# A change to a kernel

A Trainium2 kernel in Tile. Each change is traced through the code before it is run; then its result is given, and at the end why.

## The inputs

From the reference program:

~~~python
D_MODEL = 1024
BATCH = 1
SEQ = 512
DEPTH = 2
MEM_LEN = 256
BRANCH_WIDTH = D_MODEL // 2
N_BRANCH = 4
RWKV_HEAD_DIM = 64
RWKV_HEADS = BRANCH_WIDTH // RWKV_HEAD_DIM
RWKV_LORA = 64
RWKV_GN_EPS = 64e-5
MLA_NOPE = 64
MLA_ROPE = 32
MLA_V = 64
MLA_HEADS = BRANCH_WIDTH // MLA_V
MLA_Q_LORA = 3 * D_MODEL // 8
MLA_KV_LORA = D_MODEL // 4
ROPE_THETA = 10000.0
Q_BLOCK = 128
CONV_KERNEL = 31
XATTN_HEADS = 4
XATTN_HEAD_DIM = BRANCH_WIDTH // XATTN_HEADS
DEEPNORM_ALPHA = (2.0 * DEPTH) ** 0.25
DEEPNORM_BETA = (8.0 * DEPTH) ** -0.25
LN_EPS = 1e-5
RMS_EPS = 1e-6
MASK_VALUE = -1e30
RWKV_SHIFT_COLS = 3 * BRANCH_WIDTH + 2 * RWKV_LORA
SPLIT_SIZES = (
    RWKV_SHIFT_COLS, BRANCH_WIDTH,
    MLA_Q_LORA, MLA_KV_LORA, MLA_ROPE, BRANCH_WIDTH,
    2 * BRANCH_WIDTH, BRANCH_WIDTH,
    BRANCH_WIDTH, BRANCH_WIDTH,
    N_BRANCH * D_MODEL,
)
SPLIT_POINTS = tuple(int(s) for s in np.cumsum(SPLIT_SIZES)[:-1])
IN_COLS = int(sum(SPLIT_SIZES))
~~~

The reference program's inputs, by name, type and shape:

~~~text
x: float32 [1, 512, 1024]
mem: float32 [1, 256, 1024]
positions: int32 [1, 512]
w_in: float32 [2, 1024, 10016]
b_gate: float32 [2, 4, 1024]
rwkv_mu: float32 [2, 1664]
rwkv_w0: float32 [2, 512]
rwkv_w2: float32 [2, 64, 512]
rwkv_a0: float32 [2, 512]
rwkv_a2: float32 [2, 64, 512]
rwkv_k_k: float32 [2, 512]
rwkv_k_a: float32 [2, 512]
rwkv_r_k: float32 [2, 8, 64]
rwkv_lnx_g: float32 [2, 512]
rwkv_lnx_b: float32 [2, 512]
mla_q_norm: float32 [2, 384]
mla_w_uq: float32 [2, 384, 768]
mla_kv_norm: float32 [2, 256]
mla_w_ukv: float32 [2, 256, 1024]
conv_w: float32 [2, 31, 512]
conv_b: float32 [2, 512]
conv_ln_g: float32 [2, 512]
conv_ln_b: float32 [2, 512]
xattn_w_mem_kv: float32 [2, 1024, 1024]
w_o_branch: float32 [2, 4, 512, 1024]
w_out: float32 [2, 1024, 1024]
ln_g: float32 [2, 1024]
ln_b: float32 [2, 1024]
~~~

## The kernel

This version passes the check below. Parts that the changes do not touch are left out, as marked.

~~~python
import math
from contextlib import ExitStack
import numpy as np
import concourse.bass as bass
import concourse.tile as tile
from concourse import mybir
from concourse._compat import with_exitstack
F32 = mybir.dt.float32
F32R = mybir.dt.float32r
BF16 = mybir.dt.bfloat16
F16 = mybir.dt.float16
I32 = mybir.dt.int32
AF = mybir.ActivationFunctionType
ALU = mybir.AluOpType
AX = mybir.AxisListType
PSUM = bass.MemoryType.PSUM
DRAM = bass.MemoryType.DRAM
LAYERS = 2
SEQ = 512
DM = 1024
U_SLOTS = 32
# ... lines 22 to 28 stand in the diff
SPARE = 1024.0
RECENT = 12000.0
FIRST = 30
ALPHA = (2.0 * LAYERS) ** 0.25
KAPPA = 0.5 * math.exp(-0.5)
GN_EPS = 64e-5
LN_EPS = 1e-5
RMS_EPS = 1e-6
XSCALE = 128.0 ** -0.5
MSCALE = 96.0 ** -0.5
_PARTS = [
# ... lines 40 to 59 left out
class Plan:
    SAME = {"DVE": 125.0, "POOL": 105.0}
    @classmethod
    def lat(cls, a, b):
        if a == b:
            return cls.SAME.get(a, 0.0)
        return 220.0 if b == "PE" else 185.0 if a == "PE" else 130.0 if a else 0.0
    def __init__(self, keep):
        self.keep = keep
        self.clk = {"PE": 0.0, "ACT": 0.0, "DVE": 0.0, "POOL": 0.0, "SP": 0.0}
        self.t = self.wires = 0.0
        self.cut, self.cuts, self.tiled = (128, 128), 0, -1e9
        self.tasks = []
# ... lines 73 to 75 left out
        self.slots = {}
        self.count, self.watch = 0, {}
    def start(self, eng, outs, ins):
        s = self.clk.get(eng, 0.0)
# ... lines 80 to 83 left out
    def end(self, eng, t, outs, ins):
        for n in outs:
            self.done[n] = (t, eng)
        self.count += 1
        for n in outs + ins:
            self.seen[n] = max(t, self.seen.get(n, 0.0))
            if n in self.watch:
                if not self.watch[n][1] and n in outs:
                    self.watch[n][0] = self.count
                self.watch[n][1] = self.count
    def op(self, eng, cost, outs, ins, banks=()):
        t = self.start(eng, outs, ins)
        for b in banks:
            s, e = self.banks.get(b, (0.0, eng))
            if e != eng:
                t = max(t, s + self.lat(e, eng))
        t += cost
        for b in banks:
            self.banks[b] = t, eng
        self.clk[eng] = t
        self.end(eng, t, outs, ins)
# ... lines 105 to 111 stand in the diff
            self.cuts += 1
            self.tiled = self.clk["PE"]
    ISSUE = {"SP": 600.0, "ACT": 600.0, "POOL": 1000.0}
    def dma(self, key, size, outs, ins):
        t = max(self.clk[key], self.start("DMA", [n for n in outs if self.done.get(n, ("", ""))[1] != "DMA"], ins)) + self.ISSUE[key]
        self.clk[key] = t
        self.wires = max(self.wires, t + 650.0) + size / 360.0
        self.end("DMA", self.wires + 900.0, outs, ins)
    def slot(self, key, bufs, name):
        q = self.slots.setdefault(key, [])
        q.append(name)
        if len(q) > bufs:
            self.done[name] = (self.seen.get(q.pop(0), 0.0), "")
    def spawn(self, gen, t=None):
        self.tasks.append([self.t if t is None else t, gen, None])
    def _step(self, task):
        self.t = task[0]
        try:
            cond = next(task[1])
        except StopIteration:
            self.tasks.remove(task)
            return
        task[0], task[2] = self.t, cond
# ... lines 135 to 141 stand in the diff
                if callable(task[2]) and task[2]():
# ... lines 143 to 157 stand in the diff
                try:
                    blocked = next(stream)
                except StopIteration:
                    over = True
            else:
                times = [due[0]] if due is not None else []
# ... lines 164 to 171 stand in the diff
                    raise RuntimeError("nothing can go on")
    def when(self, *aps):
        return max(self.done.get(a.tensor.name, (0.0, ""))[0] for a in aps) + self.lat("", "PE")
    def due(self, *aps):
        self.t = max(self.t, *(self.done.get(a.tensor.name, (0.0, ""))[0] for a in aps))
    def now(self):
        return self.clk["PE"]
def _banks(*aps):
    res = []
    for a in aps:
        if hasattr(a, "tensor") and a.space == bass.MemoryType.PSUM:
            first = a.offset % a.ap[0][0]
            last = first + sum(s * (n - 1) for s, n in a.ap[1:])
            res += [(a.tensor.name, b) for b in range(first // 512, last // 512 + 1)]
# ... lines 186 to 188 left out
class Engine:
    def __init__(self, plan, eng, key):
        self.plan, self.eng, self.key = plan, eng, key
    def __getattr__(self, name):
        f = getattr(self.eng, name)
        def call(*a, **k):
# ... lines 195 to 197 left out
            for d in (o if name in ("activation", "copy") or self.key == "POOL" else i).shape[1:]:
# ... lines 199 to 201 left out
            regs = sum(hasattr(k.get(x), "tensor") for x in ("scale", "bias", "scalar", "scalar1", "scalar2"))
            if self.key == "ACT":
                c = (150 if psum else 115) + 0.83 * n + (150 if regs > 1 else 90 if regs or "accum_out" in k else 0)
            elif self.key == "POOL":
# ... lines 206 to 217 left out
            self.plan.op(self.key, c, outs, [x for x in _names(*args) if x not in outs], _banks(*args))
            return self.plan.keep(f(*a, **k))
        return call
class Space:
    def __init__(self, plan, pool, bufs):
        self.plan, self.pool, self.bufs, self.live = plan, pool, bufs, 0
    def take(self, shape, name, n=1, how="pe"):
        while self.live > self.bufs - n:
            yield lambda: self.live <= self.bufs - n
        self.live += n
        ts = [self.tile(shape, F32, "ps", name + "x" * i) for i in range(n)]
        self.plan.due(*ts)
        yield how
        return ts
    def free(self, n=1):
        self.live -= n
    def tile(self, shape, dt, tag, name, bufs=None):
        t = self.pool.tile(shape, dt, tag=tag, name=name, **({} if bufs is None else {"bufs": bufs}))
        self.plan.slot((id(self.pool), tag), bufs or self.bufs, t.tensor.name)
        return t
class Planned(Exception):
    pass
def places(nc, A):
    log = {}
    scratch = type(nc)("TRN2", target_bir_lowering=False, num_devices=1)
    ins = {n: scratch.dram_tensor(f"plan_{n}", a.shape, a.dtype, kind="ExternalInput").ap() for n, a in A.items()}
# ... lines 244 to 251 left out
    for name, (start, end) in log.items():
        n = max(range(U_SLOTS), key=lambda i: (ends[i] < start, ends[i] < start - APART, ends[i] if ends[i] < start - APART else -ends[i]))
        assert ends[n] < start, (name, start, sum(e >= start for e in ends))
        res[name], ends[n] = n, end
    return res
def trunk_kernel(tc, A, out):
    build(tc, A, out, {}, places(tc.nc, A))
@with_exitstack
def build(ctx: ExitStack, tc: tile.TileContext, A, out, log, slots, dbg=None):
# ... lines 261 to 263 left out
    def MM(o, lhsT, rhs, start, stop, four=False):
        n = 1
        for d in rhs.shape[1:]:
            n *= d
        k, m = lhsT.shape[0], lhsT.shape[-1]
        plan.shape(64 if k <= 64 else 128, 64 if m <= 64 else 128, lhsT.dtype == F16)
        if max(k, m) <= 64:
            c = max(0.42 * n + 1.0, 29.0) if four else max(0.83 * n + 12.0, 59.0)
        elif rhs.dtype != F32 or n < 16:
            c = max(0.4167 * n + 13.0, 109.0) * (2 if rhs.dtype == F32 else 1)
        elif m <= 64:
            c = 0.83 * n + 3.0
        else:
            c = 1.667 * n + 5.0
        plan.op("PE", c, _names(o), _names(lhsT, rhs), _banks(o))
        plan.keep(nc.tensor.matmul(o, lhsT, rhs, start=start, stop=stop))
    def TR(o, i):
        plan.shape(128, 128)
        plan.op("PE", 109.0, _names(o), _names(i), _banks(o))
        plan.keep(nc.tensor.transpose(o, i, ident))
    def DMA(o, i, name=None, key="SP"):
# ... lines 285 to 287 left out
        plan.dma(key, n, [name] if name else _names(o), _names(i))
        plan.keep(nc.sync.dma_start(o, i))
    def pool(bufs, **k):
        return Space(plan, ctx.enter_context(tc.tile_pool(bufs=bufs, **k)), bufs)
    cp = pool(1, name="cp")
    xp = pool(8, name="xp")
    wp = pool(WH, name="wp")
# ... lines 295 to 297 left out
    pp = pool(2, name="pp", space=PSUM)
    pa = pool(2, name="pa", space=PSUM)
    pg = Space(plan, None, 0)
    bank = [None, 0]
    def banks(bufs):
# ... lines 303 to 306 left out
        pg.pool = bank[0].enter_context(tc.tile_pool(name=f"pg{bank[1]}", bufs=bufs, space=PSUM, reuse_waits="tile"))
        pg.bufs = bufs
    banks(4)
    def u(name, cols=512, dt=F32, p=128):
        n = len(log)
        t = up.tile([p, cols], dt, tag=f"u{slots[n]}" if slots else "u", name=name)
        log[n] = plan.watch[t.tensor.name] = [plan.count, 0]
        return t
    def st(name, cols, bufs=8, dt=F32):
        bufs = 6 if cols in (4, 6, 24) else bufs
# ... lines 317 to 330 left out
    ps = pp.tile([128, 512], F32, tag="pp", name="first")
    for _ in range(FIRST):
# ... lines 333 to 344 left out
    def constants():
        DMA(cst, A["cst"])
        t = u("lm32", 128)
        DMA(t, A["lm"])
        once = u("once")
        DMA(once, A["once"])
        pi = cp.tile([128, 4], I32, tag="pos", name="pos")
        DMA(pi, A["pos"])
        def run():
# ... lines 354 to 359 left out
        plan.spawn(run(), plan.done[once.tensor.name][0])
        plan.spawn(rotary(pi, cc("invf")), plan.done[pi.tensor.name][0])
    def params(l):
        prm = cp.tile([128, NP], F32, tag="prm", name=f"prm{l}", bufs=2)
        DMA(prm, A["prm"][l])
        plan.due(prm)
# ... lines 366 to 379 left out
    def rotary(pi, invf):
# ... lines 381 to 391 left out
        for p in (6.0, 0.28125, 15.0 / 8192.0, 27.0 / 2 ** 18, None):
            piece = rest if p is None else p
# ... lines 394 to 401 left out
        angles.append(True)
# ... lines 403 to 406 left out
    def halves(name, t, src):
# ... lines 408 to 410 left out
        lo = u(f"{name}l{t}", 512, F32R)
        V.tensor_tensor(out=lo, in0=src, in1=h.bitcast(F32), op=ALU.subtract)
        return h, lo
    wlive = {"raw": 0, "hl": 0}
    both = set()
    def weights(name, src, parts, last=False, spare=False):
        wlive["raw"] += 1
        cols = sum(parts)
        raw = wp.tile([128, 1024], F32, tag="wr", name=name, bufs=WR)[:, 0:cols]
        DMA(raw, src)
        ws = [[] for _ in parts]
        def run():
            e = 0
            for i, (w, c) in enumerate(zip(ws, parts)):
                if last:
                    h, lo = (u(f"{name}{n}{i}", 512, F32R) for n in "hl")
                else:
# ... lines 428 to 431 left out
                    lo = wp.tile([128, 512], F32R, tag="wl", name=f"{name}l{i}")[:, 0:c]
                yield from split(h, lo, raw[:, e:e + c])
                e += c
                w.extend((h, lo))
                if spare:
                    both.add(lo.tensor.name)
                yield
            wlive["raw"] -= 1
        plan.spawn(run(), plan.done[raw.tensor.name][0])
        return ws
    def free(n=1):
        wlive["hl"] -= n
    def mm3(o, lh, ll, rh, rl, first, last):
        MM(o, lh, rl, start=first, stop=False)
        MM(o, lh, rh, start=False, stop=False)
        MM(o, ll, rh, start=False, stop=last)
    def part(xs, k):
        while len(xs) <= k:
            yield lambda: len(xs) > k
        if plan.when(*xs[k][1:]) > plan.now():
            yield plan.when(*xs[k][1:])
    spares = {}
    def narrow_low(w):
        if len(w) == 2 and w[1].tensor.name in both and plan.now() - plan.tiled < RECENT:
            both.remove(w[1].tensor.name)
# ... lines 457 to 459 left out
    def project(get, xs, name, cols=512):
        yield from part(xs, 0)
        ps = pp.tile([128, cols], F32, tag="pp", name="ps_" + name)
        spare, first = None, True
        for k in range(8):
            if k % 4 == 0:
                h, lo = yield from get()
                spare = spares.pop(lo.tensor.name, None)
            c = slice(128 * (k % 4), 128 * (k % 4) + 128)
            yield from part(xs, k)
            ops = [(h[:, c], xs[k][1]), (h[:, c], xs[k][0])]
            if k % 4 or spare is None:
                ops.append((lo[:, c], xs[k][0]))
            if spare is not None:
                if plan.cut != (128, 128) and plan.when(spare) <= plan.now():
                    ops.insert(0, (spare, xs[k - k % 4][2]))
                    spare = None
                elif k % 4 == 3:
                    ops.append((lo[:, 0:128], xs[k - 3][0]))
                    spare = None
            for n, (a, b) in enumerate(ops):
                MM(ps, a, b, start=first, stop=k == 7 and n == len(ops) - 1)
                first = False
            if k % 4 == 3:
                free()
# ... lines 485 to 487 left out
    def wide(get, ps, lhs, wait=None):
        for k in range(8):
            h, lo = yield from get()
            if wait:
                yield from wait(k)
            for b in range(len(ps)):
                xh, xl = lhs(k, b)
                mm3(ps[b], xh, xl, h, lo, k == 0, k == 7)
                if b % 2 and (k < 7 or b < 3):
                    yield
            free()
    def narrow(get, cols, blocks, name, lhs, after):
        wb = []
        for b in range(blocks):
            ps = pp.tile([128, cols], F32, tag="pp", name=f"{name}{b}")
            for k in range(8):
                if len(wb) <= k // 2:
                    wb.append((yield from get()))
                h, lo = wb[k // 2]
                c = slice(cols * (k % 2), cols * (k % 2) + cols)
                xh, xl = lhs(k, b)
                mm3(ps, xh, xl, h[:, c], lo[:, c], k == 0, k == 7)
                if b == blocks - 1 and k % 2:
                    free()
                if k in (1, 3, 5):
                    yield
            yield from after(b, ps)
# ... lines 515 to 522 left out
    HALF = [slice(0, 64), slice(64, 128)]
    X = [[] for _ in range(LAYERS + 1)]
    PRM = [None] * LAYERS
    closed = [False] * LAYERS
    MEM = [None] * LAYERS
    TOK = [A["xtok"]] + [None] * LAYERS
# ... lines 529 to 534 left out
    def memory_items(l):
        ms = []
        res = {}
        def load(pool):
            raws = []
            for i in range(4):
                raws.append(u(f"mr{i}_{l}"))
                DMA(raws[i], A["memT"][:, 512 * i:512 * i + 512])
            hl = [[pool(f"mem{n}{i}_{l}") for n in "hl"] for i in range(4)]
            for x in "kv":
                res[x] = [[u(f"{x}m{n}{i}_{l}", 512, F32R) for n in "hl"] for i in range(2)]
            for i, (h, lo) in enumerate(hl):
                plan.due(raws[i])
                yield
                yield from split(h, lo, raws[i])
                for b in range(2):
                    c = slice(256 * b, 256 * b + 256)
                    ms.append((h[:, c], lo[:, c]))
        def keep(x, i, b, ps):
            h, lo = (y[:, 256 * b:256 * b + 256] for y in res[x][i])
            return split(h, lo, ps)
        def keys(h):
            def run(get):
                ps = yield from project(get, ms, f"mk{h}_{l}", 256)
                yield from keep("k", h // 2, h % 2, ps)
                yield
            return run
        def vpart(b):
            def after(i, ps):
                yield from keep("v", i, b, ps)
                if b == i == 1:
                    MEM[l] = (res["k"], res["v"])
                yield
            def run(get):
                return narrow(get, 256, 2, f"pmv{b}{l}", lambda k, i: [x[:, 128 * i:128 * i + 128] for x in ms[k]], after)
            return run
        its = [([(A["w_mk"][l, h], (512, 512))], keys(h)) for h in range(4)]
        its += [([(A["w_mv"][l, b, kh], (512, 512)) for kh in range(2)], vpart(b)) for b in range(2)]
        return load, its, lambda: len(ms) == 8
    def half_copy(l, k, src):
        if k % 4:
            return ()
        x = xp.tile([128, 512], F16, tag="xs", name=f"xs{k}_{l}", bufs=2)
        S.activation(x, src, AF.Copy, scale=1.0 / SPARE)
        return (x,)
    def layer_items(l):
        items = []
        L = {}
        t_ = f"_{l}"
        def pr(n, i=0, w=1):
            return PRM[l][0][:, PCOL[n] + i:PCOL[n] + i + w]
        def hp(n, i=0):
            if n[:3] == "cln":
                c = PCOL[n] - PCOL["cln_g"] + i
                return PRM[l][1][:, c:c + 1]
            return PRM[l][0][:, PCOL[n] + i:PCOL[n] + i + 1]
        def item(blocks, run, ready=None, picked=None, soon=None):
            items.append((blocks, run, ready, picked, soon))
        def ch_item(i, name, after, ready=None, picked=None):
            def run(get):
                ps = yield from project(get, X[l], name + t_)
                after(ps)
                yield
            item([(A["w_ch"][l, i], (512, 512), False, True)], run, ready, picked)
        picked, adds = [0] * 4, [0] * 8
        if l == 0:
            x0 = [u(f"x0{k}") for k in range(8)]
            DMA(x0[0], A["xT"][:, 0, :])
        def begin(get):
            if l == 0:
                def loads():
                    plan.t = plan.now() + 1.0
                    yield
                    for k in range(3, 8):
                        if k == 4:
                            plan.t = 4000.0
                            yield
                        DMA(x0[k], A["xT"][:, k, :])
                        yield
                for k in (1, 2):
                    DMA(x0[k], A["xT"][:, k, :])
                plan.spawn(loads())
                def splits():
                    for k in range(8):
                        plan.due(x0[k])
                        yield
                        h = xp.tile([128, 512], F32R, tag="xh", name=f"xh{k}_0")
                        lo = xp.tile([128, 512], F32R, tag="xl", name=f"xl{k}_0")
                        yield from split(h, lo, x0[k])
                        X[0].append([h, lo])
# ... lines 625 to 636 left out
        def begin_rwkv(get):
# ... lines 638 to 641 left out
            L["lora"] = list(zip(lh, ll, lx))
# ... lines 643 to 646 left out
            for h in range(2):
                for half in HALF:
                    DMA(raws[h][half], A["w2a2"][l, HALF[h]])
            def parts():
                for h in range(2):
                    plan.due(raws[h])
# ... lines 653 to 658 left out
        def wlal(ps):
# ... lines 660 to 662 left out
            for h in range(2):
                m = L["lora"][h][2]
                S.copy(m[HALF[h]], x[HALF[h]])
                V.tensor_tensor(out=m[HALF[1 - h]], in0=x[HALF[h]], in1=m.bitcast(F32)[HALF[h]], op=ALU.subtract)
        def q3(ap, c=4):
            return ap.rearrange("p (c v) -> p c v", c=c)
        def rk2(tag, name, shape, bufs=1):
# ... lines 670 to 675 left out
        def rwkv_unit(j, hf, r, k, v):
            t = f"_{l}_{j}_{hf}"
            un = 2 * j + hf
            cs = slice(256 * hf, 256 * hf + 256)
            rr, kr, vr = r[:, cs], k[:, cs], v[:, cs]
            jc = slice(128 * j, 128 * j + 128)
# ... lines 682 to 688 left out
            z, = yield from pa.take([128, 2, 256], "zw" + t)
            for i, (h, lo, x) in enumerate(L["lora"]):
                MM(z[:, i, :], h[:, jc], x[:, cs], start=True, stop=False)
                MM(z[:, i, :], lo[:, jc], x[:, cs], start=False, stop=True)
# ... lines 693 to 696 left out
            pa.free()
# ... lines 698 to 721 left out
            g0, = yield from pg.take([128, 2, 512], "g" + t, 1, "small")
            for c2, cp, h in quads:
                c = 2 * cp + c2
                MM(g0[HALF[h ^ cp], h, 64 * c2:64 * c2 + 64], AR[HALF[h], c, 0], bt[HALF[h], 64 * c:64 * c + 64], start=True, stop=True, four=True)
            for c2, cp, h in quads:
                c = 2 * cp + c2
                MM(g0[HALF[h ^ cp], h, 128 + c2:129 + c2], sq[HALF[h], 64 * c:64 * c + 64], bones2[HALF[h], h:h + 1], start=True, stop=True, four=True)
# ... lines 729 to 736 left out
            pg.free()
# ... lines 738 to 744 left out
            def substitution():
                plan.due(Mc)
                yield
                DMA(d1.rearrange("(c p t) -> p c t", c=4, t=16), Mc)
                plan.due(d1)
# ... lines 750 to 752 left out
                plan.due(W)
# ... lines 754 to 765 left out
                plan.due(ZT)
                yield
                DMA(d2.rearrange("(q e) -> q e", q=32), ZT.rearrange("p a b -> p (a b)"))
                plan.due(d2)
# ... lines 770 to 772 left out
                zt.append(zc)
# ... lines 774 to 783 left out
            bo, = yield from pa.take([128, 256], "bo" + t)
            MM(bo, bones, rbl, start=True, stop=False)
            MM(bo, bones, rbh, start=False, stop=True)
# ... lines 787 to 790 left out
            pa.free()
            L["front"] = False
            yield lambda: L["mids"] == un
            gr, tk = yield from pg.take([128, 2, 512], "gk" + t, 2)
# ... lines 795 to 798 left out
            yield "small"
            gp = gr[:, :, 0:128].rearrange("p h (a w) -> p h a w", a=2)
            gv = gr[:, :, 128:384].rearrange("p h (a w) -> p h a w", a=2)
            at = gr[:, :, 384:512].rearrange("p h (c w) -> p h c w", c=2)
            one = [ident[half, half] for half in HALF]
            for x, src, rhs in ((gp, bt, AR[:, :, 1]), (gv, kt, AR.rearrange("p c m w -> p c (m w)"))):
                for cp, c2, h in quads:
                    c = 2 * cp + c2
                    MM(x[HALF[c2], h, cp], src[HALF[h], 64 * c:64 * c + 64], rhs[HALF[h], c], start=True, stop=True, four=True)
            for c2, cp, h in quads:
                MM(at[HALF[h ^ cp], h, c2], AR[HALF[h], 2 * cp + c2, 0], one[h], start=True, stop=True, four=True)
# ... lines 810 to 815 left out
            S.copy(by2(RA)[:, :, :, 64:128], at)
# ... lines 817 to 823 left out
            pg.free(2)
            L["read"] += hf
            L["toks"] += 1
            ps, = yield from pg.take([128, 2, 512], "nv" + t, 1, "small")
# ... lines 828 to 880 left out
            hh = ps[:, :, 256:384].rearrange("p c (a w) -> p c a w", a=2)
# ... lines 882 to 965 left out
        def rkv_items(j):
            rkv = {}
            def take(n, i):
                def after(ps):
                    d = u(f"{n}{j}" + t_)
                    mix(4 * i + j, ps, d)
                    rkv[n] = d
                    if n == "v":
                        def both():
                            for hf in range(2):
                                yield lambda: L["next"] == 2 * j + hf and not L["front"]
                                L["next"] += 1
                                L["front"] = True
                                plan.spawn(rwkv_unit(j, hf, rkv["r"], rkv["k"], rkv["v"]))
                        plan.spawn(both())
                return after
# ... lines 982 to 1053 left out
        def xhead(h, q):
# ... lines 1055 to 1069 left out
            PT = []
            for mb in range(2):
                ps, = yield from pa.take([128, 512], f"xt{h}{mb}" + t_)
                plan.due(*Ps)
# ... lines 1074 to 1079 left out
                pa.free()
                PT.append(p)
            yield
            ps, = yield from pa.take([128, 512], f"xo{h}" + t_)
            for mb in range(2):
                mm3(ps, *(x[:, 128 * h:128 * h + 128] for x in vm[mb]), *PT[mb], mb == 0, mb == 1)
# ... lines 1086 to 1088 left out
            pa.free()
            ymem[h] = y
        def xq(h):
            def after(ps):
                q = [u(f"xq{n}{h}" + t_, 512, F32R) for n in "hl"]
                S.activation(q[0], ps, AF.Copy, scale=XSCALE)
                V.scalar_tensor_tensor(out=q[1], in0=ps, scalar=XSCALE, in1=q[0].bitcast(F32), op0=ALU.mult, op1=ALU.subtract)
                plan.spawn(xhead(h, q))
            return after
        latq, latk, latT = [], [], []
        def m(name, cols, tag, bufs, p=128, dt=F32):
            return L["mp"].tile([p, cols], dt, tag=tag, name=name, bufs=bufs)
        def rope(x1, x2, ts, bc):
            for t, x, f in zip(ts, (x1, x2, x1, x2), (cos, sin, sin, cos)):
# ... lines 1103 to 1105 left out
        def lat_item(nb):
            def run(get):
                if nb == 0:
                    ps = yield from pg.take([128, 336], f"pl{nb}" + t_, 4)
                else:
                    ps = yield from pa.take([128, 336], f"pl{nb}" + t_, 2)
                    ps = [pp.tile([128, 336], F32, tag="pp", name=f"pl{nb}{i}" + t_) for i in range(2)] + ps
                for k in range(8):
                    h, lo = yield from get()
                    yield from part(X[l], k)
                    if l == nb == k == 0:
                        for n, (x, w) in enumerate(((0, h), (1, h), (0, lo))):
                            for tb in range(4):
                                MM(ps[tb], X[l][k][x][:, 128 * tb:128 * tb + 128], w, start=n == 0, stop=False)
                    else:
                        for tb in range(4):
                            xh, xl = (x[:, 128 * tb:128 * tb + 128] for x in X[l][k][:2])
                            mm3(ps[tb], xh, xl, h, lo, k == 0, k == 7)
                            if tb % 2:
                                yield
                    free()
                if nb == 0:
# ... lines 1128 to 1130 left out
                    for tb in range(4):
                        latq.append(m(f"latq{tb}" + t_, 512, "lq", 4))
                        latk.append(m(f"latk{tb}" + t_, 512, "lk", 4))
                    L["kpe"] = m("kpe" + t_, 128, "kpe", 1)
                    L["kT"] = [tuple(m(f"kT{n}{i}" + t_, 512, f"kT{n}{i}", 1, 96, F32R) for n in "hl") for i in range(4)]
                for tb in range(4):
                    if nb == 0:
                        S.copy(latq[tb][:, 0:336], ps[tb])
                        pg.free()
                    else:
# ... lines 1141 to 1143 left out
                        if tb > 1:
                            pa.free()
# ... lines 1146 to 1149 left out
            item([(A["w_lat"][l, nb, i], (336, 336)) for i in range(4)], run)
        def key_rotary():
# ... lines 1152 to 1155 left out
            ps, = yield from pa.take([128, 512], "kr" + t_)
            plan.due(kpe)
# ... lines 1158 to 1163 left out
            pa.free()
            plan.due(*kr)
            yield
            for kT in L["kT"]:
                for x, y in zip(kT, kr):
# ... lines 1169 to 1171 left out
        def latents():
# ... lines 1173 to 1182 left out
            plan.due(rsl)
# ... lines 1184 to 1188 left out
            for i in range(5):
                src, k = (latq, i) if i < 3 else (latk, i - 3)
                g = pr("q_norm", k) if i < 3 else pr("kv_norm", k)
                ps, = yield from pa.take([128, 512], f"lt{i}" + t_)
                plan.due(*src)
# ... lines 1194 to 1197 left out
                h, lo = u(f"lth{i}" + t_, 512, F32R), u(f"ltl{i}" + t_, 512, F32R)
                S.activation(h, ps, AF.Copy, scale=g)
                V.scalar_tensor_tensor(out=lo, in0=ps, scalar=g, in1=h.bitcast(F32), op0=ALU.mult, op1=ALU.subtract)
                pa.free()
                latT.append((h, lo))
        ymla = []
        L["pe"] = L["pairs"] = L["jobs"] = L["turn"] = 0
        qpe, vtok = [], []
        def token_blocks(get, ks, name, cols, after):
            w = []
            for tb in range(4):
                tk = slice(128 * tb, 128 * tb + 128)
                if tb % (512 // cols) == 0:
                    ps = pp.tile([128, 512], F32, tag="pp", name=f"{name}{tb}" + t_)
                o = ps[:, cols * tb % 512:cols * tb % 512 + cols]
                for i, k in enumerate(ks):
                    if tb == 0:
                        w.append((yield from get()))
                    mm3(o, latT[k][0][:, tk], latT[k][1][:, tk], w[i][0], w[i][1], i == 0, i == len(ks) - 1)
                    if tb == 3:
                        free()
                yield
                if cols * (tb + 1) % 512 == 0:
                    after(tb, ps)
        def latent_items():
            def pe(get):
                qp = [m(f"qp{i}" + t_, 512, "qp", 2).rearrange("p (a d) -> p a d", a=2) for i in range(2)]
                def after(tb, ps):
                    S.activation(qp[tb // 2], ps.rearrange("p (a d) -> p a d", a=2), AF.Copy, scale=MSCALE)
                    if tb == 3:
                        plan.spawn(query_rotary(qp))
                return token_blocks(get, range(3), "pqe", 256, after)
            item([(A["w_qp"][l], (256, 256, 256))], pe, lambda: len(latT) == 5)
            def values(get):
                vtok.extend(m(f"v{tb}" + t_, 512, "lk", 4) for tb in range(4))
                return token_blocks(get, range(3, 5), "pv", 512, lambda tb, ps: S.copy(vtok[tb], ps))
            item([(A["w_v"][l], (512, 512))], values, lambda: len(latT) == 5)
            for hh in range(4):
                pair_item(hh)
        def query_rotary(qp):
# ... lines 1238 to 1245 left out
            for g in range(2):
                ps, = yield from pa.take([128, 512], f"qr{g}" + t_)
                plan.due(*qp)
# ... lines 1249 to 1254 left out
                pa.free()
                qpe.append(t)
        def pair_item(hh):
            def run(get):
# ... lines 1259 to 1261 left out
                qT = [(m(f"qT{hh}{h}" + t_, 512, "lq", 4, 96, F32R),
                       m(f"qTl{hh}{h}" + t_, 512, "qo", 1, 96, F32R) if hh % 2 > h else
                       u(f"qTl{hh}{h}" + t_, 512, F32R, 96) if hh % 2 else m(f"qTl{hh}{h}" + t_, 512, "qp", 2, 96, F32R)) for h in range(2)]
                kT = [L["kT"][2 * (hh % 2) + h] for h in range(2)]
                for h in range(2):
                    r = 64 * (hh % 2) + 32 * h
                    for x, y in zip(qT[h], qpe[hh // 2]):
                        DMA(x[64:96].bitcast(F32), y[r:r + 32].bitcast(F32), f"qTpe{hh}{h}" + t_)
                for w, ks, T, n, s in ((wq, range(3), qT, "q", MSCALE), (wk, range(3, 5), kT, "k", 1.0)):
                    ps = pp.tile([128, 512], F32, tag="pp", name=f"p{n}{hh}" + t_)
                    for i, k in enumerate(ks):
                        c = slice(128 * i, 128 * i + 128)
                        mm3(ps, w[0][:, c], w[1][:, c], latT[k][0], latT[k][1], i == 0, k == ks[-1])
                        yield
                    free()
                    plan.spawn(heads(T, ps, n, s, there))
                plan.spawn(pair(hh, qT, kT, there))
            item([(A["w_qk"][l, hh], (384, 256))], run,
                 lambda: len(latT) == 5 and len(qpe) > hh // 2 and len(vtok) == 4 and (hh == 0 or MEM[l] is not None) and L["pairs"] >= hh - 1)
        def heads(T, ps, n, s, there):
            parts = [u(f"x{n}{x}" + t_, 512, F32R) for x in "hl"]
            S.activation(parts[0], ps, AF.Copy, scale=s)
            V.scalar_tensor_tensor(out=parts[1], in0=ps, scalar=s, in1=parts[0].bitcast(F32), op0=ALU.mult, op1=ALU.subtract)
            plan.due(*parts)
            yield
            for i, x in enumerate(parts):
                for h in range(2):
                    y = T[h][i]
                    DMA(y[0:64].bitcast(F32), x[HALF[h]].bitcast(F32), f"{n}{i}{h}" + y.tensor.name)
                    there.append(f"{n}{i}{h}" + y.tensor.name)
        def pair(hh, qT, kT, there):
            yield lambda: L["turn"] == hh and len(there) == 8
            mo, = yield from pg.take([128, 512], f"mo{hh}" + t_)
            plan.t = max(plan.t, *(plan.done[x][0] for x in there + [f"qTpe{hh}1" + t_]))
            yield
            left = [4]
            for i in range(4):
                both = [None, None]
                for h in range(2):
                    while L["jobs"] == 3:
                        yield lambda: L["jobs"] < 3
                    L["jobs"] += 1
                    plan.spawn(mla_block(hh, h, i, (qT[h], kT[h]), mo, both, left))
                    yield
            L["turn"] += 1
        def mla_block(hh, h, i, T, mo, both, left):
            n = 128 * i + 128
            dg = slice(128 * i, n)
            q = f"{hh}{h}{i}" + t_
            ps, = yield from pg.take([128, n], "ms" + q)
            mm3(ps, *(x[:, dg] for x in T[0]), *(x[:, 0:n] for x in T[1]), True, False)
            MM(ps[:, dg], idb, causal, start=False, stop=True)
# ... lines 1314 to 1317 left out
            yield
            S.activation(P, ps, AF.Exp, bias=nm, accum_out=sm)
            pg.free()
            yield
            V.reciprocal(sm, sm)
            V.tensor_scalar(out=P, in0=P, scalar1=sm, scalar2=None, op0=ALU.mult)
            yield
            ps, = yield from pg.take([128, n], "mt" + q)
            for kb in range(i + 1):
                TR(ps[:, 128 * kb:128 * kb + 128], P[:, 128 * kb:128 * kb + 128])
            yield
            PT = m("mPT" + q, 512, "mPT", 4)[:, 0:n]
            S.copy(PT, ps)
            pg.free()
            both[h] = PT
            L["jobs"] -= 1
            if both[1 - h] is None:
                return
            yield "small"
            for kb in range(i + 1):
                for half, x in zip(range(2), both):
                    MM(mo[HALF[half], dg], vtok[kb][:, 128 * hh + 64 * half:128 * hh + 64 * half + 64], x[:, 128 * kb:128 * kb + 128], start=kb == 0, stop=kb == i)
            left[0] -= 1
            if left[0] == 0:
                L["pairs"] += 1
                yield
                yo = u(f"mo{hh}" + t_)
                S.copy(yo, mo)
                pg.free()
                ymla.append(yo)
                if len(ymla) == 4:
                    close_phase()
                    L["mla"] = True
        merged = [None] * 8
        added = [0] * 4
        def turn(n):
            return L["pairs"] > 1 if n == 3 else added[{1: 3, 2: 1, 0: 2}[n]] >= (7 if n == 1 else 6)
        def gate_items(n, base, name, ready, ys, res, op):
            for i in range(4):
                def after(ps, i=i):
                    t = sp.tile([128, 512], F32, tag="tg", name=f"t{name}{i}" + t_)
                    S.activation(t, ps, AF.Tanh, scale=0.5)
                    g = u(f"{name}{i}" + t_)
                    V.scalar_tensor_tensor(out=g, in0=t, scalar=1.0, in1=ps, op0=ALU.add, op1=ALU.mult)
                    def fin():
                        yield lambda: ready(i)
                        y = ys[i]
                        op(i, y, g)
                        if i == 0:
                            dump(f"y_{name}{l}", y)
                        yield lambda: turn(n)
                        plan.due(y)
                        yield
                        res[i] = yield from halves(f"y{name}{i}", t_, y)
                    plan.spawn(fin())
                def count():
                    picked[n] += 1
                ch_item(base + i, f"{name}{i}", after, lambda i=i: ready(i) or n == 0 and added[2] == 8, count)
        def fin(d):
            merged[d] = yield from halves(f"mg{d}", t_, merged[d])
        def merge_items(n, ys):
            for d2 in range(4):
                def gate(get, d):
                    ps = yield from project(get, X[l], f"m{n}{d}" + t_)
                    t = sp.tile([128, 512], F32, tag="tg", name=f"tm{n}{d}" + t_)
                    S.activation(t, ps, AF.Tanh, scale=0.5, bias=hp("b_gate", 8 * n + d))
                    yield
                    return t
                def run(get, d2=d2):
                    wo, ts = [], []
                    for b in range(2):
                        d = 2 * d2 + b
                        while len(ts) <= (1 if d2 == 0 and n != 3 else b):
                            ts.append((yield from gate(get, 2 * d2 + len(ts))))
# ... lines 1392 to 1394 left out
                        while not all(y is not None for y in ys):
                            yield lambda: all(y is not None for y in ys)
                        yield plan.when(*[y[1] for y in ys])
                        wh, wl = wo[b]
                        ps = pp.tile([128, 512], F32, tag="pp", name=f"po{n}{d}" + t_)
                        for k in range(4):
                            c = slice(128 * k, 128 * k + 128)
                            mm3(ps, wh[:, c], wl[:, c], ys[k][0], ys[k][1], k == 0, k == 3)
                            if k == 1:
                                yield
                        free()
                        if merged[d] is None:
# ... lines 1407 to 1414 left out
                        adds[d] += 1
                        added[n] += 1
                        if adds[d] == 4:
                            plan.spawn(fin(d))
                blocks = [(A["w_ch"][l, CH_M + 8 * n + 2 * d2], (512, 512), False, True), (A["w_o"][l, n, d2], (512, 512)), (A["w_ch"][l, CH_M + 8 * n + 2 * d2 + 1], (512, 512), False, True)]
                if d2 == 0 and n != 3:
                    blocks = [blocks[0], blocks[2], blocks[1]]
                item(blocks, run, lambda: all(y is not None for y in ys), None, lambda: picked[n] == 4)
        def plain(i, y, g):
            V.tensor_tensor(out=y, in0=y, in1=g, op=ALU.mult)
        def half(i, y, g):
# ... lines 1426 to 1428 left out
        Y = [[None] * 4 for _ in range(4)]
        E = {}
        def end_items():
            zn, zw = 2, 512
            def cut(xs, i):
                return xs[zw * i // 512][:, zw * i % 512:zw * i % 512 + zw]
            def start(get):
# ... lines 1436 to 1438 left out
                last = l + 1 == LAYERS
# ... lines 1440 to 1443 left out
                def affine(ll):
                    res = []
                    for n in ("ln_g", "ln_b"):
                        for i in range(2):
                            b = ep.tile([128, 512], F32, tag=f"{n}{i}{ll}", name=f"{n}{i}_{ll}" + t_)
                            DMA(b, A[n][ll, 512 * i:512 * i + 512].unsqueeze(0).to_broadcast([128, 512]))
                            res.append(b)
                    return res
                E["y"] = [0] * 4
                if l:
                    ab = affine(l - 1)
                    def residual():
                        for i in range(zn):
                            for tb in range(4):
                                z, g, b = E["z"][tb][i], cut(ab[:2], i), cut(ab[2:], i)
# ... lines 1459 to 1474 left out
                if last:
# ... lines 1476 to 1481 left out
            if not E:
                item([], start)
                E["n"] = 0
                return
            item([], ahead)
            E["n"], E["bs"] = 0, []
            def last_item():
                def run(get):
                    wb = []
                    for tb in range(4):
                        for c in (slice(0, 256), slice(256, 512)) if tb == 3 else (slice(0, 512),):
                            ps = pp.tile([128, 512], F32, tag="pp", name=f"pz1{tb}{c.start}" + t_)[:, c]
                            for k in range(8):
                                if len(wb) <= k:
                                    wb.append((yield from get()))
                                h, lo = wb[k]
                                mm3(ps, *(x[:, 128 * tb:128 * tb + 128] for x in merged[k]), h[:, c], lo[:, c], k == 0, k == 7)
# ... lines 1499 to 1501 left out
                item([(A["w_out"][l, 1, i], (512, 512), i > 0) for i in range(4)], run)
            def out_after(tb, ps, col):
                w = min(ps.shape[1], zw)
                for c in range(col, col + ps.shape[1], w):
# ... lines 1506 to 1510 left out
                    if c == 0:
                        E["bs"].append(st(f"lbs{tb}" + t_, 24))
# ... lines 1513 to 1520 left out
            def out_item(half):
# ... lines 1522 to 1525 left out
                def run(get):
                    ps = yield from pg.take([128, 512], f"pz{half}" + t_, 4)
                    yield from wide(get, ps, lambda k, tb: [x[:, 128 * tb:128 * tb + 128] for x in merged[k]], there)
                    def after():
                        for tb in range(4):
                            yield from out_after(tb, ps[tb], 512 * half)
                            pg.free()
                    plan.spawn(after())
                    yield
                item([(A["w_out"][l, half, i], (512, 512)) for i in range(4)], run)
            def quarter_item(cb):
                def run(get):
                    return narrow(get, 256, 4, f"pz{cb}" + t_, lambda k, tb: [x[:, 128 * tb:128 * tb + 128] for x in merged[k]],
                                  lambda tb, ps: out_after(tb, ps, 256 * cb))
                item([(A["w_out"][l, 1, 2 * cb - 4 + i], (512, 512)) for i in range(2)], run)
# ... lines 1541 to 1550 left out
            def norm(tb):
                z, bs = E["z"], E["bs"][tb]
                last = l + 1 == LAYERS
                mv, rs = st(f"lmv{tb}" + t_, 2), st(f"lrs{tb}" + t_, 1)
                V.bn_aggr(mv, bs.rearrange("p (a b) -> p a b", a=4))
                if last:
                    V.tensor_scalar(out=rs, in0=mv[:, 1:2], scalar1=16.0 * LN_EPS, scalar2=None, op0=ALU.add)
                    G.tensor_tensor(out=rs, in0=rs, in1=mhalf[:, 0:1], op=ALU.pow)
                    for i in range(2):
                        V.scalar_tensor_tensor(out=z[tb][i], in0=z[tb][i], scalar=mv[:, 0:1], in1=E["ab"][i], op0=ALU.subtract, op1=ALU.mult)
                        plan.t = plan.clk["DVE"]
                        yield
                    plan.due(rs)
                    yield
                    for i in range(2):
                        V.scalar_tensor_tensor(out=z[tb][i], in0=z[tb][i], scalar=rs, in1=E["ab"][2 + i], op0=ALU.mult, op1=ALU.add)
                        plan.spawn(store(tb, i))
                        plan.t = plan.clk["DVE"]
# ... lines 1569 to 1582 left out
                for k in range(8):
                    ps, = yield from pa.take([128, 512], f"xT{k}" + t_)
                    plan.due(*[z[tb][k // 4] for tb in range(4)])
# ... lines 1586 to 1590 left out
                    h = xp.tile([128, 512], F32R, tag="xh", name=f"xh{k}_{l + 1}")
                    lo = xp.tile([128, 512], F32R, tag="xl", name=f"xl{k}_{l + 1}")
                    S.activation(f, ps, AF.Identity, scale=pr("ln_g", k), bias=pr("ln_b", k))
                    pa.free()
                    S.copy(h, f)
                    V.tensor_tensor(out=lo, in0=f, in1=h.bitcast(F32), op=ALU.subtract)
                    X[l + 1].append((h, lo, *half_copy(l + 1, k, f)))
# ... lines 1598 to 1639 left out
    def stream(items):
        items, todo, held, runs = list(items), [], [], []
        count, look = [0], [1]
# ... lines 1643 to 1654 left out
        def prefetch():
            while len(held) < look[0] + (0 if items else 2) and wlive["raw"] < WR:
                if not todo:
# ... lines 1658 to 1660 left out
                    blocks, run, _, picked, _ = items.pop(n)
# ... lines 1662 to 1669 left out
        def get():
            while not held:
                prefetch()
                if not held:
                    yield lambda: wlive["raw"] < WR
            if not held[0]:
                yield lambda: held[0]
            w = held.pop(0)
            narrow_low(w)
            if held:
                narrow_low(held[0])
            prefetch()
            yield plan.when(*w)
            return w
# ... lines 1684 to 1693 left out
    plan.run(stream([it for l in range(LAYERS) for it in layer_items(l)]))
# ... lines 1695 to 1739 left out
    a["w_ch"] = np.stack([tiles(chm[l], 128, 8)[:, 0] for l in range(L)])
# ... lines 1741 to 1764 left out
        prm.append(np.concatenate([p[n] for n, _ in _PARTS], 1))
# ... lines 1766 to 1768 left out
def kernel(**inputs):
# ... lines 1770 to 1773 left out
    aps = {n: nc.dram_tensor(f"in_{n}_dram", a.shape, mybir.dt.from_np(a.dtype), kind="ExternalInput").ap()
# ... lines 1775 to 1780 left out
~~~

## The check

Each version is built for the chip and then run in the instruction-level simulator with its race detector on. The run must end, and the outputs must be finite and agree with the reference within bounds. A version can fail by a data race, a semaphore race, a deadlock, NaN or inf, wrong values, a read of memory that it has not written, or a refusal by the build. The simulator fills memory that was never written with NaN and refuses most reads of bytes that still belong to an earlier tile. Tile gives a tile its slot at its first write; tiles of one tag take their slots in the order in which the code first writes them, while other ready work may be reordered; a deadlock over slots is found when the kernel is built. The race detector takes semaphore waits and drains, with what follows from them, as order. Queue order serves between TensorE's matmuls and transposes, except in the row-tile case below; on another engine it does not order a compute instruction's write after an earlier compute instruction's read, whatever the distance. It also counts as data races, when nothing orders them, two engines on one PSUM bank and 32-partition quadrant, reads included; two matmuls from different row tiles of one tiling mode into one bank and quadrant; and two Pool instructions in which different Q7 cores both read or both write the same 16 partitions, the cores being counted from each operand's start partition. A wait on an engine's compute instruction covers its earlier compute instructions. Most reads of SBUF or PSUM bytes last written under another tensor's name are refused, padding included.

## Change 1, to the kernel above

~~~diff
--- before.py
+++ after.py
@@ -22,7 +22,8 @@
 APART = 150
 ORDER = ["z0", "m0", "m1", "z2", "m2", "m4", "z3", "m3", "m5"]
 LOOK = 4
-GATHER = 3000.0
+JOIN = 3
+GATHER = 6000.0
 WR = 2
 WH = 6
 WS = 3
@@ -105,7 +106,7 @@
         self.t = max(self.t, t)
     def shape(self, k, m, quick=False):
         if (k, m) != self.cut:
-            self.clk["PE"] += 98.0 if self.cut != (128, 128) or (k, m) != (128, 128) else 0.0
+            self.clk["PE"] += 130.0 if self.cut != (128, 128) or (k, m) != (128, 128) else 0.0
             if (k, m) == (128, 128) and not quick:
                 self.clk["PE"] += 108.0
             self.cut = k, m
@@ -135,7 +136,7 @@
         if cond in ("pe", "small"):
             task[0] += self.lat("", "PE")
     def run(self, stream):
-        blocked, over, last = None, False, 0.0
+        blocked, over, idle = None, False, False
         while True:
             now = self.now()
             for task in self.tasks:
@@ -143,15 +144,15 @@
                     task[0], task[2] = max(task[0], now), None
                 elif task[2] == "slack":
                     task[0] = max(task[0], self.clk["DVE"])
-            if self.cut != (128, 128):
-                last = now
-            wait = last + GATHER if self.cut == (128, 128) and not over else 0.0
+            ready = sum(x[2] == "small" and x[0] <= now for x in self.tasks)
+            hold = GATHER if self.cut == (128, 128) and not over and not idle and ready < JOIN else 0.0
             due = min((x for x in self.tasks if not callable(x[2])),
-                      key=lambda x: max(x[0], wait) if x[2] == "small" else x[0], default=None)
-            at = due and (max(due[0], wait) if due[2] == "small" else due[0])
+                      key=lambda x: x[0] + hold if x[2] == "small" else x[0], default=None)
+            at = due and (due[0] + hold if due[2] == "small" else due[0])
             if blocked == "pe" or callable(blocked) and blocked() or isinstance(blocked, float) and blocked <= now:
                 blocked = None
             if due is not None and at <= now:
+                idle = False
                 self._step(due)
             elif blocked is None and not over:
                 self.t = now
@@ -164,8 +165,10 @@
                 if isinstance(blocked, float):
                     times.append(blocked)
                 if times:
-                    last = 0.0
-                    self.clk["PE"] = max(now, min(times))
+                    idle = not idle and hold > 0.0
+                    if not idle:
+                        self.clk["PE"] = max(now, min(times))
+                    continue
                 elif over and not self.tasks:
                     return
                 else:
~~~

### Trace

1. The hunks, in order.
 - Constants: `GATHER` goes from 3000.0 to 6000.0 and `JOIN = 3` is new. No tile is touched.
 - `Plan.shape`: the modelled cost of changing the tile cut goes from 98 to 130. Only `clk["PE"]` is affected.
 - `run`, first line: `last` becomes `idle`.
 - `run`, choice of task: `wait` (an absolute time) becomes `hold` (a delay added to a task's own time), zero when the cut is not (128, 128), when the stream is over, when idle, or when three small tasks are ready.
 - `run`, else branch: the first pass with a positive hold sets `idle` and goes round without moving the clock.
 No shape, index, pool tag, bank or semaphore is edited. What changes is the order in which generators emit instructions.

2. Can the new loop spin for ever? Take cut (128, 128), one small task at x[0]=5000, now=5500, stream blocked until 7000. Trip 1: ready=1, hold=6000, at=11000>5500, so the else branch is reached; times=[5000, 7000]; `idle = not idle and hold > 0.0` gives True; the clock stays. Trip 2: `not idle` is false, hold=0, at=5000≤5500, so `idle = False` and the task steps. It ends.

3. The same with the task at 6500: trip 1 sets idle; trip 2 has hold=0, at=6500>5500, reaches the else branch, idle becomes False and the clock goes to min(6500, 7000)=6500. Trip 3: hold=6000, at=12500, idle True. Trip 4: hold 0, at 6500≤6500, step. Progress on every second trip at worst. With hold already zero, `at` equals due[0], which exceeds now, so `max(now, min(times))` advances.

4. Does the `continue` hide the termination test? With no due task and no float, `times` is empty and control falls to `elif over and not self.tasks: return`, or to the raise. With `over` set, hold is 0. The last trip therefore returns as before. The names `ready`, `hold` and `idle` are all assigned before use, and no read of `last` or `wait` survives in the printed body of `run`.

5. Can a held small task make the planner raise "nothing can go on"? That raise needs every task to wait on a callable, and the stream to wait on one too or to be over. A small task is not callable, so it always appears as `due`, and the idle pass releases it. The conditions on `L["front"]`, `L["mids"]`, `L["pairs"]` and `added` are counters or flags, not times, so a late small task delays them but does not strand them.

6. PSUM slots of `pg`. `take` waits until `self.live <= self.bufs - n`; `free` follows the emission of the last read. In MLA, `mo` takes one, and `while L["jobs"] == 3` limits score blocks to three, each holding one `ms` or `mt` tile. A block that has yielded "small" has already done `pg.free()`, so a waiting pair holds only `mo`. For the next `mo`, `L["pairs"] >= hh - 1` keeps at most two head pairs' accumulators alive. No tile is first written while `bufs` others still have unissued readers.

7. Bank and row-tile hazards. The `g0` matmuls are emitted within one generator step and the `gp`, `gv` and `at` matmuls within a later one, in loops that the diff leaves as they were; their output banks and quadrants come from the index `h` and from `HALF[h ^ cp]` and `HALF[c2]`, not from timing. For `mo`, each (half, dg) group runs start to stop over `kb in range(i + 1)` with no yield, so no second `first_mm` in that bank and quadrant falls inside an open group. On the Trainium skill's PSUM page a `first_mm` clears status bits and not data, so finished columns survive whichever pair comes next.

8. Does a longer hold overfill a rotating tag? The time-dependent one is `PT = m("mPT" + q, 512, "mPT", 4)`. A block executes `L["jobs"] -= 1` before `yield "small"`, so `jobs` does not count a PT that waits for its product. Two waiting pairs hold 2×2=4 PTs, all four slots. `JOIN = 3` could ask for a third pair, whose first PT is the fifth.

9. Numbers for that. Blocks are spawned h0i0, h1i0, h0i1, h1i1, h0i2. The fifth starts once h0i0 has copied its PT and lowered `jobs` from 3. It then needs score matmuls, the row statistic, Exp, reciprocal, scaling, transposes and the copy, each handed over only at a stream yield. In `project` the stream may emit three matmuls of 226 ns (0.4167·512+13) between two yields, about 0.7 µs; in merge items six, about 1.4 µs. So the fifth copy comes roughly 5 to 8 µs after the first, against a hold of at most 6 µs for pair 0. Any blocked stream, any third small task (RWKV tasks count if they overlap) or a cut already small ends the hold sooner. The margin is thin and not certain.

10. What if the fifth copy is emitted first? `S.copy(PT, ps)` must wait for PT1's slot, whose release waits for the `mo` matmuls emitted later. Those read PT1, PT2 and `vtok`, none of which depends on the fifth PT, so ready work could move ahead of the copy. Whether `plan.keep` pins each engine's order is in lines left out. If it does, a PE write to a `pg` tile recycled from the fifth `mt` would wait for the stalled ACT copy ahead of those matmuls, and the build would find a cycle. Step 8's concern stays open as a possibility.

11. The `u` slots. `places` runs the same plan dry, assigns among 32 tags by first write and last use, and asserts `ends[n] < start`. Longer holds may lengthen RWKV lifetimes, but the total cannot be formed from the printed lines. The assignment is recomputed for the new order, so no stale slot number is used.

12. The `spares` path. `narrow_low` tests `plan.now() - plan.tiled < RECENT`, so a different set of blocks may use the F16 copy. `project` either inserts `(spare, xs[k - k % 4][2])` or at k%4==3 appends `(lo[:, 0:128], xs[k - 3][0])`. In both cases each product is added exactly once, so values move only by rounding.

13. Weighing. The loop terminates, the PSUM counters are independent of timing, and accumulation groups stay closed. The riskiest access is the fifth `mPT` write, possible only if a pair waits nearly the full 6 µs and engine order is pinned; no printed line forbids it, though idle release and `ready < JOIN` shorten the wait. A failed slot assertion ranks below it. Neither is certain, so a pass is narrowly more likely, with a deadlock over slots at build as the main alternative.

Verdict before the run: it passes the check (chance of passing: 57 in 100).

### Result

The version deadlocked.

~~~text
DeadlockException: Deadlock detected!
Tile w30_1924 (needed by I-1925, InstDMACopy from kernel.py::292) is waiting for a slot of tag 'wr' of pool 'wp' (bufs=2); all of that tag's slots are held by w28_1821, w29_1823.
Tile mPT100_0_1759 (needed by I-1760, InstTensorCopy from kernel.py::222) is waiting for a slot of tag 'mPT' of pool 'mp0' (bufs=4); all of that tag's slots are held by mPT002_0_1629, mPT003_0_1699, mPT012_0_1672, mPT013_0_1739.
Tile mt110_0_1779 (needed by I-1782, InstMatmult from kernel.py::286) is waiting for a slot of tag 'ps' of pool 'pg1' (bufs=4); all of that tag's slots are held by mo0_0_1358, ms101_0_1741, ms111_0_1761, mt100_0_1751.
If the tiles on a line above must be live at the same time, raise bufs= for their tag or give some of them another tag.
  line 1780, in kernel: with tile.TileContext(nc) as tc:
~~~

## Trying a fix

Steps 8 and 10 found it. The two waiting pairs are mPT002 with mPT012 and mPT003 with mPT013; the fifth tile is mPT100, of the next head. Its copy keeps mt100 in pg1, so mt110 lacks a slot; w30 likely waits behind that.

~~~diff
--- before.py
+++ after.py
@@ -1205,5 +1205,5 @@
                 latT.append((h, lo))
         ymla = []
-        L["pe"] = L["pairs"] = L["jobs"] = L["turn"] = 0
+        L["pe"] = L["pairs"] = L["jobs"] = L["turn"] = L["mpts"] = 0
         qpe, vtok = [], []
         def token_blocks(get, ks, name, cols, after):
@@ -1330,4 +1330,7 @@
                 TR(ps[:, 128 * kb:128 * kb + 128], P[:, 128 * kb:128 * kb + 128])
             yield
+            while L["mpts"] == 4:
+                yield lambda: L["mpts"] < 4
+            L["mpts"] += 1
             PT = m("mPT" + q, 512, "mPT", 4)[:, 0:n]
             S.copy(PT, ps)
@@ -1341,4 +1344,5 @@
                 for half, x in zip(range(2), both):
                     MM(mo[HALF[half], dg], vtok[kb][:, 128 * hh + 64 * half:128 * hh + 64 * half + 64], x[:, 128 * kb:128 * kb + 128], start=kb == 0, stop=kb == i)
+            L["mpts"] -= 2
             left[0] -= 1
             if left[0] == 0:
~~~

A fifth mPT copy is now emitted only after the product matmuls of a waiting pair, so its slot no longer depends on later instructions. No SBUF is added. A block at the gate keeps its mt slot and its job, but waiting pairs need neither and the idle pass releases them. Four unpaired tiles would strand the gate, though the cap of three on `jobs` and the spawn order rule that out. The larger risk is an RWKV tag or a u slot behind left-out lines that the longer hold overfills. Chance of passing: 77 in 100.

The patched version passed the check.

The run confirms that counting unconsumed `mPT` tiles closes the deadlock, and no second fault showed; the patched version was not run on a chip. The patch cures the fault: a fifth copy is emitted only after a pair's products. `JOIN`, `GATHER` and the idle pass stay. It delays the emission of a softmax block's copy while four tiles wait. The link to `w30` remains a guess.

## Why change 1 failed

The deciding rule, from the code and the message, is that a slot stays held until its readers have run, and when no other slot of the tag can come free, a reader that is ordered behind the blocked write, directly or through a chain of other waits, can never release it. Here the chain crosses two engines: the copy into `mPT100` waits for the product matmuls, they stand behind the transposes into `mt110` on the PE, and those transposes wait for a `pg1` slot, such as the one that `mt100` holds until the copy has run. That the product matmuls may not move ahead of the transposes is inferred from the message, because the lines of `plan.keep` are left out. `L["jobs"] -= 1` comes before `yield "small"`, so `jobs` never bounded the waiting tiles. Before the change `last + GATHER`, with 3000 counted from the last small-cut work and so possibly already past, kept the wait short: protection by timing only.

On a chip. The build stops while the instructions are being ordered, so no program exists and nothing reaches a chip.

The trace in hindsight. Step 9 went wrong, and step 13 with it. Step 8 had the right tag and step 10 the right chain. Step 9 then measured from the first PT ("5 to 8 µs after the first"), using only the opening blocks of the first head pair. The hold starts at a pair's `yield "small"`, after its second PT. `while L["jobs"] == 3` lets other blocks already be in flight, and `L["turn"] += 1` lets the next head pair's blocks follow, which is where the fifth tile came from.

`JOIN = 3` against four slots at two per pair means that MLA pairs alone cannot reach the join count without a fifth and a sixth slot. Step 9 counted the join as relief. Its "The fifth starts once h0i0 has copied its PT" is also false: with `jobs` capped at 3, that copy admits the fourth block, h1i1, and the fifth needs a second block's copy.

Step 6 was too sure: "No tile is first written while `bufs` others still have unissued readers" counts `pg.free()` at emission, but a stalled ACT copy keeps the slots held. The `u` assertion, the second concern, did not fire in the patched version, which keeps the longer hold.

To carry over. When a change lets a scheduler postpone the consumer of a rotating tag, count the tiles all postponed consumers hold against `bufs`, start the delay at the consumer's own yield, and include producers already in flight. A join threshold that needs more tiles than the tag has slots cannot be relied on to end the wait.
